# A change to a kernel

A Trainium2 kernel in raw Bass. Each change is traced through the code before it is run; then its result is given, and at the end why.

## The inputs

From the reference program:

~~~python
D_MODEL = 1024
BATCH = 1
SEQ = 256
DEPTH = 2
N_MIXERS = 2
N_GLA_LAYERS = (DEPTH + 1) // 2
N_SB_LAYERS = DEPTH // 2
D_FF = 2816
EPS = 1e-6
GLA_HEADS = 4
GLA_DK = D_MODEL // 2
GLA_DV = D_MODEL
GLA_HK = GLA_DK // GLA_HEADS
GLA_HV = GLA_DV // GLA_HEADS
GLA_GATE_RANK = 16
GLA_GATE_TAU = 16.0
GLA_CHUNK = 64
GLA_IN_COLS = GLA_DK + GLA_DK + GLA_DV + GLA_DV + GLA_GATE_RANK
SB_HEADS = 16
SB_HD = D_MODEL // SB_HEADS
SB_QBLOCK = 128
SB_IN_COLS = 3 * D_MODEL
DEPTH_2 = 1
N_META = 16
NORM_EPS = 1e-6
SSM_WIDTH = D_MODEL // 2
SSM_GROUP = 16
SSM_GROUPS = SSM_WIDTH // SSM_GROUP
SSM_STATE = 64
ML_WIDTH = D_MODEL
ML_HEADS = 4
ML_HEAD_DIM = ML_WIDTH // ML_HEADS
ML_CHUNK = 64
ML_CONV = 4
ML_QKV_BLOCK = 4
PEER_HEADS = 8
PEER_NKEYS = 128
PEER_EXPERTS = PEER_NKEYS * PEER_NKEYS
PEER_TOPK = 16
PEER_QDIM = 256
PEER_HALF = PEER_QDIM // 2
PEER_TOKEN_BLOCK = 256
IN_COLS = SSM_WIDTH + 2 * ML_WIDTH + 2 * D_MODEL
_drawn_inputs = setup_inputs
def setup_inputs(seed=0):
    out = dict(first_inputs(seed))
    for name, value in second_inputs(seed + 1).items():
        if name != "x":
            out[name + "_2"] = value
    return out
def setup_inputs(seed=0):
    import zlib
    import numpy as np
    out = dict(_drawn_inputs(seed))
    spreads = {}
    factors = {'ffn2_norm': 3.636,
     'gla_o_norm': 3.187,
     'ssm_a_re_2': 64.0,
     'ssm_a_im_2': 40.656,
     'ssm_log_dt_2': 42.64,
     'ssm_b_re_2': 51.456,
     'ssm_b_im_2': 51.44,
     'ssm_c_re_2': 53.32,
     'ssm_c_im_2': 53.64,
     'ssm_w_glu_2': 10.582,
     'ssm_b_glu_2': 178.587,
     'ml_conv_b_2': 3.092,
     'ml_norm_g_2': 4.697,
     'norm2_g_2': 5.113,
     'final_norm_g_2': 21.953,
     'ml_skip_2': 3.249}
    for name, (base, spread) in spreads.items():
        noise = np.random.default_rng([zlib.crc32(name.encode()), seed]).standard_normal(out[name].shape)
        drawn = base * np.exp(spread * noise) if base else spread * noise
        out[name] = __import__('jax').numpy.asarray(drawn.astype(out[name].dtype))
    for name, factor in factors.items():
        out[name] = (out[name] * factor).astype(out[name].dtype)
    return out
~~~

## The kernel

This version passes the check below. Parts that the changes do not touch are left out, as marked.

~~~python
from contextlib import ExitStack
import numpy as np
import concourse.bass as bass
from concourse import mybir
F32 = mybir.dt.float32
BF16 = mybir.dt.bfloat16
F32R = mybir.dt.float32r
U32 = mybir.dt.uint32
ACT = mybir.ActivationFunctionType
ALU = mybir.AluOpType
AX_X = mybir.AxisListType.X
P = 128
D = 1024
DC = D // P
SEQ = 256
META = 16
# ... lines 17 to 19 left out
GLA_H, GLA_K, GLA_V, GLA_RANK, GLA_C = 4, 128, 256, 16, 64
# ... lines 21 to 37 left out
PE_H, PE_K, PE_N = 8, 16, 128
HK = PE_H * PE_K
PE_SLOTS = 8
PE_EXP_AT = 5
PE_TILES_FIRST = 4
PE_TILE_AT = {n: PE_TILES_FIRST + i for i, n in enumerate((4, 9, 16, 23, 31, 38, 46, 53, 61, 68, 75, 82))}
# ... lines 44 to 79 left out
GAIN = {n: i for i, n in enumerate(
    ("ffn1_0", "mix_0", "ffn2_0", "ffn1_1", "mix_1", "ffn2_1", "final", "norm1", "norm2", "last"))}
class Counted:
    def __init__(self, sem):
        self.sem, self.n = sem, 0
    def __call__(self, ins):
        self.n += 1
        return ins.then_inc(self.sem, 1)
    def settle(self, eng):
        eng.wait_ge(self.sem, self.n)
# ... lines 90 to 92 left out
    def take(self, *dims):
        n = int(np.prod(dims))
        a = self.t[:, self.at:self.at + n]
        self.at += n
        assert self.at <= self.width, self.at
        if len(dims) == 2:
            a = a.rearrange("p (a b) -> p a b", b=dims[1])
        elif len(dims) == 3:
            a = a.rearrange("p (a b c) -> p a b c", b=dims[1], c=dims[2])
        elif len(dims) == 4:
            a = a.rearrange("p (a b c d) -> p a b c d", b=dims[1], c=dims[2], d=dims[3])
        return a
# ... lines 105 to 137 left out
    hi, lo = (p.rearrange("p (c m) -> p c m", c=kc) for p in parts_of(k, n))
# ... lines 139 to 148 left out
def mm_both(k, pe, n, bank, arrives=None, leaves=None):
    hi, lo = (p.rearrange("p (c m) -> p c m", c=DC) for p in parts_of(k, n))
    halves = k.ps[:, bank, :].rearrange("p (a t) -> p a t", a=2)
    for c in range(DC):
        if arrives is not None:
            pe.wait_ge(arrives[0], arrives[1] + c + 1)
        pe.matmul(halves, hi[:, c, :], k.xs[:, :, c, 0:SEQ], start=(c == 0), stop=False, skip_group_check=True)
# ... lines 156 to 160 left out
def refill(k, act, n, i=None):
# ... lines 162 to 170 left out
    act.activation(parts_of(k, m)[0], raw_slot(k, m), ACT.Copy).then_inc(k.hi_done, 1)
# ... lines 172 to 175 left out
def keep_warm(k, pe, count, bank=4, lo=0):
    for _ in range(count):
# ... lines 178 to 186 left out
def norm_act(k, act, r, e, x, gain, between=lambda: None, late_first=True, behind=lambda: None):
    if k.x_mode == "fed":
        for c in range(DC):
            act.wait_ge(*k.x_made[c])
            act.activation(k.xs[:, 0, c, 0:SEQ], k.x_chunk(c), ACT.Copy, scale=gain_col(k, gain, c)).then_inc(k.xh_ready, 1)
# ... lines 192 to 196 left out
    for i in range(4):
# ... lines 198 to 200 left out
        act.activation(k.sq[:, 2 * i:2 * i + 2, 0:SEQ] if i else sum_bank(k, 7), src, ACT.Square).then_inc(k.sq_ready, 1)
# ... lines 202 to 209 left out
    act.activation(k.rms[:, 0:SEQ], k.ps[:, 7, 0:SEQ], ACT.Sqrt, bias=k.eps, scale=1.0 / D).then_inc(k.rms_ready, 1)
# ... lines 211 to 214 left out
def copy_x(k, act, x):
    for h in range(2):
        act.activation(x[:, 4 * h:4 * h + 4, :], k.x_half(h), ACT.Copy).then_inc(k.x_copied, 1)
def mm_pair(k, pe, n0, outs, e, t0=0, T=SEQ):
    if k.x_mode == "projected":
        pe.wait_ge(k.xl_ready, DC * e + 2)
    for i, out in enumerate(outs):
        wait_packet(k, pe, n0 + i)
        hi, lo = (p.rearrange("p (c m) -> p c m", c=DC) for p in parts_of(k, n0 + i))
# ... lines 224 to 228 left out
    for i, out in enumerate(outs):
        hi = parts_of(k, n0 + i)[0].rearrange("p (c m) -> p c m", c=DC)
# ... lines 231 to 273 left out
def norm_rstd(k, dve, r, T=SEQ):
    dve.wait_ge(k.rms_ready, r + 1)
    k.dve(dve.reciprocal(k.rstd[:, 0:T], k.rms[:, 0:T]))
# ... lines 277 to 291 left out
def columns_act(k, act, q):
    act.wait_ge(k.col_ss, q + 1)
    act.activation(k.rcol, k.ps[:, 5:7, 0], ACT.Sqrt, bias=k.eps, scale=1.0 / D).then_inc(k.col_rms, 1)
def columns_dve(k, dve, q, ready=None):
    dve.wait_ge(k.col_rms, q + 1)
    if ready is None:
        k.dve(dve.reciprocal(k.rcol, k.rcol))
        k.dve.settle(dve)
    else:
        dve.reciprocal(k.rcol, k.rcol).then_inc(ready, 1)
# ... lines 302 to 305 left out
        k.dve_tiles += engs.count("D")
# ... lines 307 to 315 left out
def setup(k, block):
    @block.vector
    def _(dve):
        k.dve(dve.memset(k.eps, EPS))
        k.dve(dve.memset(k.eps_eps, EPS * EPS))
        k.dve(dve.memset(k.quarter, TWO_PI / 4))
        k.dve(dve.memset(k.ones, 1.0))
        k.dve(dve.memset(k.one_col, 1.0))
        k.dve(dve.memset(k.neg_ones, -1.0))
        k.dve(dve.memset(k.zero_bf, 0.0))
        k.dve(dve.memset(k.ones_row, 1.0))
    @block.gpsimd
    def _(pool):
        k.pool(pool.memset(k.ident, 1.0))
        k.pool(pool.memset(k.keep_ge, 1.0))
        k.pool(pool.memset(k.keep_gt, 1.0))
        k.pool(pool.memset(k.neg_tri, -1.0))
        k.pool(pool.memset(k.head_row, 1.0))
        k.pool(pool.memset(k.block4, 1.0))
        k.pool(pool.iota(k.iota16, pattern=[[0, 16], [1, 16]], base=0, channel_multiplier=0,
                         allow_small_or_imprecise_dtypes=True))
        k.pool.settle(pool)
        k.pool(pool.affine_select(out=k.ident, in_=k.ident, compare_op=ALU.is_equal, fill=0.0, base=0,
                                  pattern=[[1, P]], channel_multiplier=-1))
        k.pool(pool.affine_select(out=k.keep_ge, in_=k.keep_ge, compare_op=ALU.is_ge, fill=0.0, base=0,
                                  pattern=[[1, P]], channel_multiplier=-1))
        k.pool(pool.affine_select(out=k.keep_gt, in_=k.keep_gt, compare_op=ALU.is_gt, fill=0.0, base=0,
                                  pattern=[[1, P]], channel_multiplier=-1))
        k.pool(pool.affine_select(out=k.neg_tri, in_=k.neg_tri, compare_op=ALU.is_ge, fill=0.0, base=0,
                                  pattern=[[-1, P]], channel_multiplier=1))
        k.pool(pool.affine_select(out=k.head_row, in_=k.head_row, compare_op=ALU.is_equal, fill=0.0, base=0,
                                  pattern=[[1, ML_H], [0, P]], channel_multiplier=-1))
        k.pool(pool.affine_select(out=k.block4, in_=k.block4, compare_op=ALU.is_ge, fill=0.0, base=0,
                                  pattern=[[-4, 32]], channel_multiplier=1))
        k.pool.settle(pool)
        k.pool(pool.affine_select(out=k.block4, in_=k.block4, compare_op=ALU.is_ge, fill=0.0, base=3,
                                  pattern=[[4, 32]], channel_multiplier=-1))
    @block.gpsimd
    def _(pool):
        pool.engine_nop().then_inc(k.consts_made, 1)
# ... lines 356 to 364 left out
def weights_in(k, block, wstream):
    @block.sync
    def _(sp):
        (x_dst, x_src), (gain_dst, gain_src) = k.first_loads
        sp.dma_start(gain_dst, gain_src).then_inc(k.x_in, 16)
        sp.dma_start(k.raw[:, 0, :], wstream[0]).then_inc(k.landed[0], 16)
        sp.dma_start(x_dst, x_src).then_inc(k.x_in, 16)
        for n in range(1, RAW):
            sp.dma_start(k.raw[:, n, :], wstream[n]).then_inc(k.landed[n], 16)
        for dst, src in k.small_loads:
            sp.dma_start(dst, src).then_inc(k.small_in, 16)
        w0, p0 = AT["w_out"], AT["peer_q"]
        full = w0 // RAW
        assert w0 % RAW == 0
        with sp.Fori(1, full) as i:
            for s in range(RAW):
                sp.wait_ge(k.lo_done, (i - 1) * RAW + (s + 1))
                sp.dma_start(k.raw[:, s, :], wstream[bass.ds(i * RAW + s, 1)].rearrange("a p m -> p (a m)")
                             ).then_inc(k.landed[s], 16)
        sp.wait_ge(k.mix_ready, 3 * DC)
        for j in range(DC):
            sp.dma_start(k.w_last[:, j, :], wstream[w0 + j]).then_inc(k.last_in[j // 2], 16)
        sp.dma_start(query_slot(k, 14), wstream[p0 + 14]).then_inc(k.query_in[4], 16)
        for n in range(RAW):
            sp.wait_ge(k.lo_done, w0 + n - RAW + 1)
            sp.dma_start(query_slot(k, n), wstream[p0 + n]).then_inc(k.landed[n % RAW], 16)
        for j in range(2 * SPLIT):
            if j % 2 == 0:
                sp.wait_ge(k.tile_done, w0 - SPLIT + j // 2 + 1)
            sp.dma_start(query_slot(k, RAW + j), wstream[p0 + RAW + j]).then_inc(k.query_in[j // 2], 16)
        sp.dma_start(query_slot(k, 15), wstream[p0 + 15]).then_inc(k.query_in[5], 16)
def low_parts(k, block, first, last):
    @block.gpsimd
    def _(pool):
        def one(n, i=None):
            pool.wait_ge(k.hi_done, n + 1 if i is None else i * BODY + (n + 1))
            hi, lo = parts_of(k, n)
            pool.tensor_tensor(lo, raw_slot(k, n), hi.bitcast(F32), ALU.subtract).then_inc(k.lo_done, 1)
        turns = (last - first) // BODY
        if turns > 1:
            with pool.Fori(0, turns) as i:
                for j in range(BODY):
                    one(first + j, i)
        for n in range(first + BODY * turns if turns > 1 else first, last):
            one(n)
def s5_functions(k, act, part):
# ... lines 411 to 413 left out
    else:
# ... lines 415 to 418 left out
        act.activation(k.s5_half, k.s5_theta, ACT.Sin, scale=0.5).then_inc(k.s5_act, 1)
def s5_steps(k, dve):
# ... lines 421 to 452 left out
    yield n16, lambda: k.dve(dve.reciprocal(t[5], t[4]))
# ... lines 454 to 487 left out
    for p in range(S5_PARTS):
        c = slice(n * p, n * p + n)
        yield n * TOK, rounded(p, c)
        yield n * TOK, folded(p, c)
def s5_angles(k, act, first, last):
    act.wait_ge(k.s5_turns, 1)
    for c in range(first, min(last, S5_C)):
        act.activation(k.s5_es[:, c, :], k.s5_iota, ACT.Copy, scale=k.s5_tmp[0][:, c:c + 1]).then_inc(k.s5_angle, 1)
def s5_table(k, act, p):
# ... lines 497 to 501 left out
    act.activation(es, es, ACT.Sin, scale=-S5_TURN)
    act.activation(ec, ec, ACT.Sin, bias=k.quarter, scale=-S5_TURN).then_inc(k.s5_made, 1)
def feed_forward(k, block, q, gain, packet, at_end=lambda dve: None):
# ... lines 505 to 511 left out
    halves = lambda bank: k.ps[:, bank, :].rearrange("p (a t) -> p t a", a=2)
# ... lines 513 to 517 left out
    def _(act):
        def first_part(n):
            act.wait_ge(k.landed[n], 16)
            act.activation(parts_of(k, n)[0], raw_slot(k, n), ACT.Copy).then_inc(k.hi_done, 1)
        def first_high(c):
            act.activation(k.xs[:, 0, c, 0:SEQ], x[:, c, :], ACT.Copy, scale=gain_col(k, gain, c)).then_inc(k.xh_ready, 1)
        def first_parts():
            act.preload_act_table(ACT.Square)
# ... lines 526 to 555 left out
    def _(dve):
# ... lines 557 to 577 left out
        def one(b, f, n_gate, n_up, second=False):
# ... lines 579 to 584 left out
            dve.tensor_reduce(k.gate_t[:, b, :], halves(4 + b), AX_X, ALU.add).then_inc(k.gate_ready, 1)
# ... lines 586 to 588 left out
            dve.tensor_reduce(h, halves(6 + b), AX_X, ALU.add).then_inc(k.up_summed, 1)
# ... lines 590 to 613 left out
    def _(pe):
# ... lines 615 to 628 left out
        def down(b, n, wait, f, begin=False, stop=False):
# ... lines 630 to 660 left out
def add_projection(k, block, packet, ready, count, bank, gain, beside=(), by_chunk=False, beside_dve=lambda dve: None, whole=False, first=1):
    tiles = Tiles(k, ["D"] * 8)
# ... lines 663 to 668 left out
    def _(pe):
        for n in range(8):
            if n == 0:
                pe.wait_ge(ready, count - DC + first if by_chunk else count)
            wait_packet(k, pe, packet + n)
            arrives = (ready, count - DC) if n == 0 and by_chunk else None
            mm_both(k, pe, packet + n, bank[n], arrives, k.xs_free if n == 7 else None).then_inc(k.tile_done, 1)
    @block.scalar
    def _(act):
        def copy(n):
            act.wait_ge(k.dve_emptied, base + n + 1)
            if n >= 6:
                act.wait_ge(k.xl_ready, DC * e + n + 1)
            act.activation(k.x[:, n, META:TOK], tile(n), ACT.Copy).then_inc(k.x_copied, 1)
        def high(c):
            if c < DC - 1:
                act.wait_ge(k.xs_free, frees + c + 1)
            act.wait_ge(k.dve_emptied, base + c + 1)
            if whole:
                act.activation(k.over_xs[:, 0, c, 0:SEQ], tile(c), ACT.Copy, scale=gain_col(k, gain, c)
                               ).then_inc(k.xl_ready, 1)
                return
            act.activation(k.xs[:, 0, c, 0:SEQ], tile(c), ACT.Copy, scale=gain_col(k, gain, c)).then_inc(k.xh_ready, 1)
        for n in range(6):
            refill(k, act, packet + n)
            copy(n)
            for step in beside[n:n + 1]:
                step(act)
        for c in range(6):
            high(c)
        refill(k, act, packet + 6)
        high(6)
        high(7)
        copy(6)
        copy(7)
    @block.vector
    def _(dve):
        def add(n):
            dve.wait_ge(k.tile_done, packet + n + 1)
            k.dve(dve.tensor_tensor(k.x[:, n, META:TOK], k.ps[:, bank[n], SEQ:2 * SEQ], k.x[:, n, META:TOK], ALU.add))
            k.dve.settle(dve)
            dve.tensor_tensor(tile(n), tile(n), k.x[:, n, META:TOK], ALU.add).then_inc(k.dve_emptied, 1)
        def rest(c):
            dve.wait_ge(k.xh_ready, DC * e + c + 1)
            dve.scalar_tensor_tensor(out=k.xs[:, 1, c, 0:SEQ], in0=tile(c), scalar=gain_col(k, gain, c),
                                     in1=k.xs[:, 0, c, 0:SEQ].bitcast(F32), op0=ALU.mult, op1=ALU.subtract
                                     ).then_inc(k.xl_ready, 1)
        for n in range(7):
            add(n)
            if n == 1:
                beside_dve(dve)
        if whole:
            add(7)
            return
        for c in range(late):
            rest(c)
        add(7)
        for c in range(late, DC):
            rest(c)
    k.x_mode, k.late = "projected", packet + 7
def wide_packets(k, pe, n0, banks, free, lo=0, hi=4):
# ... lines 730 to 733 left out
        hi, lo = (p.rearrange("p (c m) -> p c m", c=2) for p in parts_of(k, n0 + j))
# ... lines 735 to 740 left out
def gated_linear_attention(k, block, gain):
# ... lines 742 to 748 left out
    take = k.arena.take
    H, B, C = GLA_H, GLA_B, GLA_C
# ... lines 751 to 765 left out
    rms = take(H, SEQ)
    wlr = sm["w_lr"].rearrange("p (c m) -> p c m", c=DC)
    tiles = Tiles(k, ["D"] * 20)
# ... lines 769 to 775 left out
    def _(act):
# ... lines 777 to 781 left out
        k.act(act.activation(az, az, ACT.Exp, scale=-1.0))
        k.act.settle(act)
        act.activation(az, az, ACT.Ln, bias=k.one_col).then_inc(k.gla_act, 1)
# ... lines 785 to 787 left out
        for h in range(H):
            for i in range(B):
                act.activation(eq[:, h, C * i:C * (i + 1)], cum[:, h, C * i:C * (i + 1)], ACT.Exp,
                               bias=down_[:, h, i:i + 1], scale=1.0 / 16)
                last = act.activation(ek[:, h, off[i]:off[i + 1]], cum[:, h, 0:C * (i + 1)], ACT.Exp,
                                      bias=up[:, h, i:i + 1], scale=-1.0 / 16)
# ... lines 794 to 796 left out
        def square(h):
            act.wait_ge(k.gla_o, h + 1)
            act.activation(osq[:, h, :], ps[:, 6 + h % 2, :], ACT.Square).then_inc(k.gla_sq, 1)
        def root(i):
            q = rms[:, 2 * i:2 * i + 2, :]
            act.wait_ge(k.gla_ss, i + 1)
            k.act(act.activation(q, ps[:, 4 + i, :].rearrange("p (a t) -> p a t", a=2), ACT.Ln,
                                 bias=k.eps, scale=1.0 / GLA_V))
            k.act.settle(act)
            act.activation(q, q, ACT.Exp, scale=-0.5).then_inc(k.gla_rms, 1)
# ... lines 807 to 813 left out
        def high(h):
            act.wait_ge(k.gla_normed, h + 1)
            act.wait_ge(k.tile_done, p0 + 24)
            act.activation(k.xs[:, 0, 2 * h:2 * h + 2, 0:SEQ], o[:, h, :].rearrange("p (e t) -> p e t", e=2), ACT.Copy
# ... lines 818 to 826 left out
    def _(dve):
# ... lines 828 to 901 left out
        def normed(h):
# ... lines 903 to 905 left out
            dve.tensor_tensor(oh, oh, bcast(rms[:, h, :], 2), ALU.mult).then_inc(k.gla_normed, 1)
# ... lines 907 to 933 left out
    def _(pe):
# ... lines 935 to 1008 left out
def gate_weights(k, dve):
    dve.wait_ge(k.w_if_in, 16)
    for m, name in enumerate(("wq", "wk", "wv")):
# ... lines 1012 to 1017 left out
    for i, m in enumerate((0, 2)):
# ... lines 1019 to 1021 left out
def stick_breaking(k, block, gain, ins):
# ... lines 1023 to 1029 left out
    take = k.arena.take
# ... lines 1031 to 1037 left out
    tiles = Tiles(k, ["D"] * 20)
# ... lines 1039 to 1047 left out
    def _(act):
        norm_act(k, act, r, e0, x, gain, between=lambda: s5_functions(k, act, 0))
        def softplus(p):
# ... lines 1051 to 1056 left out
            k.act(act.activation(a, a, ACT.Exp, scale=-1.0))
            k.act.settle(act)
            act.activation(a, a, ACT.Ln, bias=k.one_col).then_inc(k.sb_ln, 1)
# ... lines 1060 to 1076 left out
        for p in range(3, PAIRS + 1):
            if p == PAIRS // 2:
                act.wait_ge(k.gains_made, 1)
                act.dma_start(k.w_if, ins["w_if"]).then_inc(k.w_if_in, 16)
# ... lines 1081 to 1084 left out
    def _(dve):
# ... lines 1086 to 1139 left out
        for p in range(3, PAIRS + 2):
# ... lines 1141 to 1147 left out
            for _, step in tables[0:2] if p == 3 else tables[p - 2:p - 1]:
# ... lines 1149 to 1151 left out
    def _(pe):
# ... lines 1153 to 1230 left out
def between_act(k, act, r1, e, final):
# ... lines 1232 to 1234 left out
    act.activation(k.xs[:, 0, :, 0:META], k.meta_ps, ACT.Copy).then_inc(k.meta_high, 1)
    act.wait_ge(k.gains_made, 1)
    for c in range(DC):
        act.wait_ge(*k.x_made[c])
        act.activation(k.xs[:, 0, c, META:TOK], k.x_chunk(c), ACT.Copy, scale=k.both_gains[:, c:c + 1]).then_inc(k.xh_ready, 1)
    late_refill(k, act)
    for i in range(4):
        if i % 2 == 0:
            act.wait_ge(k.xl_ready, DC * e + 2 * i + 4)
        act.activation(k.sq[:, 2 * i:2 * i + 2, 0:SEQ] if i else sum_bank(k, 6), k.x_pair(i), ACT.Square
                       ).then_inc(k.sq_ready, 1)
    for c in range(DC):
        out = k.sq_gf[:, c, META:TOK] if c > 1 else sum_bank(k, 7)[:, c, :]
        i = act.activation(out, k.x_chunk(c), ACT.Square, scale=gains[:, final * DC + c:final * DC + c + 1])
# ... lines 1249 to 1252 left out
    act.activation(k.rms[:, META:TOK], k.ps[:, 6, 0:SEQ], ACT.Identity, bias=k.eps_eps, scale=EPS / D).then_inc(k.eps_part, 1)
    act.activation(k.rms_first, k.ps[:, 6, 0:SEQ], ACT.Sqrt, bias=k.eps, scale=1.0 / D).then_inc(k.rms_ready, 1)
    act.wait_ge(k.var_made, 1)
    act.activation(k.rms, k.rstd, ACT.Sqrt).then_inc(k.rms_ready, 1)
def between_pe(k, pe, r1):
    pe.wait_ge(k.meta_summed, 1)
    for n, (sq, t0, b) in enumerate(((k.sq, 0, 6), (k.sq_gf, META, 7))):
# ... lines 1260 to 1265 left out
def between_low(k, dve, e):
    k.dve(dve.memset(k.rms[:, 0:META], EPS))
# ... lines 1268 to 1275 left out
def between_rstd(k, dve, r1):
# ... lines 1277 to 1279 left out
    dve.scalar_tensor_tensor(out=k.rstd, in0=k.ps[:, 7, 0:TOK], scalar=1.0 / D, in1=k.rms, op0=ALU.mult, op1=ALU.add
                             ).then_inc(k.var_made, 1)
    dve.wait_ge(k.rms_ready, r1 + 2)
    k.dve(dve.reciprocal(k.rstd, k.rms))
    k.dve.settle(dve)
def input_and_states(k, block, final, gain):
# ... lines 1286 to 1290 left out
    take = k.arena.take
# ... lines 1292 to 1306 left out
    tiles = k.in_tiles = Tiles(k, ["D"] * 36)
# ... lines 1308 to 1314 left out
    def _(act):
        between_act(k, act, r, e0, final)
        for n in range(36):
            refill(k, act, p0 + n)
            if n in S5_SINES_AT:
                s5_table(k, act, S5_SINES_AT[n])
            if n == 3:
                act.wait_ge(k.dve_emptied, tiles.base[0] + 4)
                for to, at in ((0, P // 2), (P // 2, 0)):
                    act.dma_start(k.u_turned[to:to + P // 2], k.u[at:at + P // 2, 1:4, :]).then_inc(k.small_in, 16)
            c = n - CONV_AT
            if 0 <= c < DC:
                act.wait_ge(k.dve_emptied, tiles.base[0] + 4 + c + 1)
                if c >= 4:
                    act.wait_ge(k.ml_conv, c - 3)
                act.activation(k.xc[:, c, :], k.xm[:, c, 0:TOK], ACT.Identity, bias=sm["conv_b"][:, c:c + 1],
                               scale=cw[:, c, 0:1])
                for j in range(1, 4):
                    i = act.activation(k.taps[:, c % 4, j - 1, :], k.xm[:, c, j:j + TOK], ACT.Copy, scale=cw[:, c, j:j + 1])
                i.then_inc(k.ml_tap, 1)
            if n in SIGMOIDS_AT:
                lo = SIGMOIDS_AT[n]
                act.wait_ge(k.dve_emptied, tiles.base[0] + 12 + lo + DC)
                s = k.sig[:, lo:lo + DC, :]
                act.activation(s, s, ACT.Sigmoid).then_inc(k.sig_made, 1)
            c = 2 * (n - SILU_AT)
            if 0 <= c < DC:
                for i in range(c, c + 2):
                    act.wait_ge(k.ml_conv, i + 1)
                    act.activation(k.xc[:, i, :], k.xc[:, i, :], ACT.Silu).then_inc(k.ml_xc, 1)
        act.preload_act_table(ACT.Gelu_apprx_tanh)
        for j in range(4):
            act.wait_ge(k.s5_y, j + 1)
            act.activation(y[:, j, :], y[:, j, :], ACT.Gelu_apprx_tanh).then_inc(k.s5_gelu, 1)
    @block.vector
    def _(dve):
# ... lines 1351 to 1372 left out
        for c in range(S5_C):
# ... lines 1374 to 1395 left out
            p, seq = products[c % 4], slice(META, TOK)
# ... lines 1397 to 1405 left out
        k.dve(dve.reciprocal(k.rms_first, k.rms_first))
# ... lines 1407 to 1414 left out
    def _(pe):
# ... lines 1416 to 1434 left out
        def cu(j):
# ... lines 1436 to 1438 left out
            for i, w in enumerate((cre, cre, cim, cim)):
# ... lines 1440 to 1461 left out
def convolve(k, block, first, last):
    @block.gpsimd
    def _(pool):
# ... lines 1465 to 1502 left out
def mlstm(k, block):
    ps, sm = k.ps, k.small
    spans = ((0, P), (P, P), (2 * P, TOK - 2 * P))
    cols = ((0, SEQ), (SEQ, P + META), (SEQ + P + META, META))
# ... lines 1507 to 1509 left out
    take = k.arena.take
# ... lines 1511 to 1535 left out
    rms = old[:, 6 * SEQ:8 * SEQ].rearrange("p (b t) -> p b t", b=2)
    sT = dm
    part = lambda a, i, n=P: a[0:n, cols[i][0]:cols[i][0] + cols[i][1]]
    R = slice(0, ML_H)
    @block.scalar
    def _(act):
        act.wait_ge(k.s5_h, S5_C)
        def q_copied(c):
            act.wait_ge(k.ml_qkv, 2 * c + 1)
            act.activation(q_all[:, c, :], ps[:, (2 * c) % 4, 0:TOK], ACT.Copy).then_inc(k.act_emptied, 1)
        def vt_copied(s):
            n = spans[s][1]
            for half in range(2):
                act.wait_ge(k.ml_vt, 2 * s + half + 1)
                act.activation(vt[s][0:n, half * 512:(half + 1) * 512], ps[0:n, 4 + half, :], ACT.Copy).then_inc(k.ml_vtc, 1)
        act.wait_ge(k.ml_gate, 1)
        act.activation(g8[0:2 * ML_H, :], ps[0:2 * ML_H, 4, 0:TOK], ACT.Identity, bias=k.b_if[:, :]).then_inc(k.ml_act, 1)
# ... lines 1553 to 1558 left out
        k.act(act.activation(az[R, :], az[R, :], ACT.Exp, scale=-1.0))
        k.act.settle(act)
        act.activation(az[R, :], az[R, :], ACT.Ln, bias=k.one_col[R, :]).then_inc(k.ml_act, 1)
# ... lines 1562 to 1564 left out
        for j in range(4):
# ... lines 1566 to 1568 left out
            act.activation(yg[:, j, :], ps[:, glu_bank[j], 0:SEQ], ACT.Sigmoid, bias=sm["b_glu"][:, j:j + 1]
# ... lines 1570 to 1578 left out
        def decays(h):
# ... lines 1580 to 1583 left out
            for i, (lo, n) in enumerate(spans):
                act.activation(part(dm[:, b], i, n), ps[0:n, b, asks[i] - META:SEQ], ACT.Exp, bias=ccol[0:n, i, h:h + 1],
                               scale=-1.0)
            act.activation(em[:, b, :], ps[:, b, SEQ:2 * SEQ], ACT.Exp, scale=-1.0).then_inc(k.ml_exp, 1)
        def inverse(h):
# ... lines 1589 to 1592 left out
            act.activation(d, d, ACT.Exp, scale=-1.0).then_inc(k.ml_inv, 1)
        def root(h):
            q = rms[:, h % 2, :]
            act.wait_ge(k.ml_ss, h + 1)
            k.act(act.activation(q, ps[:, ss_bank[h], 0:SEQ], ACT.Ln, bias=k.eps, scale=1.0 / ML_D))
            k.act.settle(act)
            act.activation(q, q, ACT.Exp, scale=-0.5).then_inc(k.ml_rms, 1)
        def square(h):
# ... lines 1601 to 1603 left out
            act.activation(hsq[:, h % 2, :], ps[:, head_bank[h], :], ACT.Square).then_inc(k.ml_sq, 1)
        def high(h):
            act.wait_ge(k.ml_normed, h + 1)
            act.activation(k.xs[:, 0, 2 * h:2 * h + 2, 0:SEQ], ps[:, head_bank[h], :].rearrange("p (e t) -> p e t", e=2),
                           ACT.Copy).then_inc(k.ml_high, 1)
# ... lines 1609 to 1633 left out
    def _(dve):
# ... lines 1635 to 1670 left out
        for s, (lo, n) in enumerate(spans):
# ... lines 1672 to 1678 left out
        def weighted(h):
# ... lines 1680 to 1682 left out
            for i, (lo, n) in enumerate(spans):
# ... lines 1684 to 1691 left out
            two = cols[2][0]
# ... lines 1693 to 1712 left out
        def normed(h):
            dve.wait_ge(k.ml_rms, h + 1)
            o = ps[:, head_bank[h], :].rearrange("p (e t) -> p e t", e=2)
            for e in range(2):
                c = 2 * h + e
                k.dve(dve.scalar_tensor_tensor(out=o[:, e, :], in0=o[:, e, :], scalar=sm["ml_g"][:, c:c + 1],
                                               in1=rms[:, h % 2, :], op0=ALU.mult, op1=ALU.mult))
# ... lines 1720 to 1756 left out
    def _(pe):
# ... lines 1758 to 1814 left out
        for s, (lo, n) in enumerate(spans):
# ... lines 1816 to 1823 left out
        def scores(h):
# ... lines 1825 to 1828 left out
            for i, (lo, n) in enumerate(spans):
# ... lines 1830 to 1833 left out
        def weigh(o, lhs, b):
            for i, (lo, n) in enumerate(spans):
# ... lines 1836 to 1886 left out
def mix_out(k, block, ins):
# ... lines 1888 to 1893 left out
    def _(pe):
        def some(n, chunks):
            hi, lo = (p.rearrange("p (c m) -> p c m", c=DC) for p in parts_of(k, packet + n))
            for c in chunks:
                if c == 0:
                    wait_packet(k, pe, packet + n)
                if n == 0 and c % 2 == 0:
                    pe.wait_ge(k.mix_ready, sums - DC + c + 2)
                last = matmul3(pe, ps[:, bank[n], 0:SEQ], hi[:, c, :], lo[:, c, :], k.xs[:, 0, c, 0:SEQ], k.xs[:, 1, c, 0:SEQ],
                               c == 0, c == DC - 1, skip_group_check=True)
            if chunks[-1] == DC - 1:
                last.then_inc(k.tile_done, 1)
        some(0, (0, 1))
        k.last_squares()
        some(0, (2, 3))
        some(1, (0, 1, 2, 3))
        some(2, (0, 1, 2, 3))
        for n in range(3):
            some(n, (4, 5))
        for n in range(3):
            some(n, (6, 7))
        for n in range(3, 8):
            wait_packet(k, pe, packet + n)
            mm_packet(k, pe, packet + n, ps[:, bank[n], 0:SEQ]).then_inc(k.tile_done, 1)
    @block.scalar
    def _(act):
        act.dma_start(k.peer_gain, bcast_rows(ins["rows"], 0)).then_inc(k.rows_in, 16)
        act.dma_start(k.peer_keys, ins["keys"]).then_inc(k.keys_in, 16)
        for n in range(DC):
            refill(k, act, packet + n)
    @block.vector
    def _(dve):
        def total(n, lo=0, hi=SEQ):
            b, s = ps[:, bank[n], lo:hi], k.sig[:, 8 + n, lo:hi]
            k.dve(dve.tensor_tensor(b, b, k.sig[:, 16 + n, lo:hi], ALU.mult))
            k.dve.settle(dve)
            dve.tensor_tensor(s, b, s, ALU.add).then_inc(k.mix_ready, 1)
        dve.wait_ge(k.sig_made, 3)
        for n in range(DC):
            dve.wait_ge(k.tile_done, packet + n + 1)
            if n < DC - 1:
                total(n)
            else:
                total(n, 0, P)
                total(n, P, SEQ)
def peer(k, block, gain, ins, out):
# ... lines 1940 to 1945 left out
    T = (slice(0, P), slice(P, SEQ))
    area = lambda n, t: ps[:, 2 + n // 4, P * (n % 4):P * (n % 4 + 1)] if t else ps[:, 2 + n % 2, 0:P]
    take = k.arena.take
    NS = PE_SLOTS
    GROUPS = 2 * PE_H
    SLOTS = GROUPS * PE_K
# ... lines 1952 to 1955 left out
    ring = [take(2 * D) for _ in range(NS - 2)]
    k.sq = take(DC, TOK)
    ring = ring[4:] + ring[:4]
# ... lines 1959 to 1961 left out
    ring.insert(2, k.small_all[:, old:old + 2 * D])
    ring.insert(3, k.sq.rearrange("p c t -> p (c t)")[:, 0:2 * D])
# ... lines 1964 to 1968 left out
    wc = wk.rearrange("p a b -> p (a b)")
    val, idx, idf = take(2, PE_K), take(2, PE_K).bitcast(U32), take(2, PE_K)
    cv, ci = take(PE_K), take(PE_K).bitcast(U32)
    ab, abf, sel = take(2, PE_K).bitcast(U32), take(2, PE_K), take(2, PE_K)
    one = k.head_all
    gate, total = take(2, PE_K), take(2)
    ids = take(2, PE_K).bitcast(U32)
# ... lines 1976 to 1981 stand in the diff
    def acc(t):
        return ps[:, banks[t][0]:banks[t][1], :]
    def half_at(n, t):
        return ps[:, n % 2, (n // 2 * 2 + t) * P:(n // 2 * 2 + t + 1) * P]
    @block.scalar
    def _(act):
        def square(t, i):
            if t:
                act.wait_ge(k.col_ss, cq + 1)
            act.activation(sq[:, 2 * i:2 * i + 2, :], x[:, 2 * i:2 * i + 2, T[t]], ACT.Square).then_inc(k.sq_ready, 1)
        def scaled(t, c):
            act.wait_ge(k.dve_emptied, emptied + DC * t + c + 1)
            act.activation(k.over_xs[:, 0, c, T[t]], x[:, c, T[t]], ACT.Copy, scale=gain_col(k, gain, c)
                           ).then_inc(k.xl_ready, 1)
        def half(n, t):
# ... lines 1997 to 1999 left out
            act.activation(qT[:, n, T[t]], half_at(n, t), ACT.Copy).then_inc(k.act_emptied if t else k.pr_q, 1)
        def half_scores(h, t):
            act.wait_ge(*((k.pr_s, h + 7) if t else (k.pr_s0, h + 1)))
            act.activation(sc[:, t, h, :], ps[:, 4 + h, t * 256:(t + 1) * 256], ACT.Copy).then_inc(k.pr_sc, 1)
        def tile(n):
            act.wait_ge(*((k.pr_s, n // 2 - 3) if n >= 8 else (k.pr_s0, n // 2 - 1)))
            act.wait_ge(k.tile_done, p0 + order(n) + 1)
            act.activation(qT[:, n % 4, :], ps[:, n % 4, 0:SEQ], ACT.Copy).then_inc(k.act_emptied, 1)
        def scores(h):
            act.wait_ge(k.pr_s, h - 1)
            for t in range(2):
                act.activation(sc[:, t, h, :], ps[:, 4 + h % 2, t * 256:(t + 1) * 256], ACT.Copy).then_inc(k.pr_sc, 1)
        def columns(t):
            act.wait_ge(k.col_ss, cq + t + 1)
            act.activation(k.rcol[:, t:t + 1], ps[:, 5 - t, 0:1], ACT.Sqrt, bias=k.eps, scale=1.0 / D).then_inc(k.col_rms, 1)
        def exponentials(g):
            act.wait_ge(k.pr_g, g + 1)
            act.activation(gate[:, g % 2, :], gate[:, g % 2, :], ACT.Exp, scale=k.rcol[:, g // PE_H:g // PE_H + 1],
                           accum_out=total[:, g % 2:g % 2 + 1]
                           ).then_inc(k.pr_e, 1)
        def slot(n):
            g, b, s = n // PE_K, (n // PE_K) % 2, n % PE_K
            act.wait_ge(k.px_dot, n + 1)
            k.act(act.activation(acts[:, b, s:s + 1], dots[:, b, s:s + 1], ACT.Gelu_apprx_tanh))
            if s == 0:
                act.wait_ge(k.pr_gate, g + 1)
            k.act.settle(act)
            k.act(act.activation(w[:, b, s:s + 1], acts[:, b, s:s + 1], ACT.Copy, scale=gate[:, b, s:s + 1]))
            if n >= 4:
                act.wait_ge(k.px_free, n - 3)
            k.act.settle(act)
# ... lines 2031 to 2036 stand in the diff
                k.act(act.activation(sqs[:, i * 512:(i + 1) * 512], acc(t)[:, i, :], ACT.Square, accum_out=ssq[:, 2 * t + i:2 * t + i + 1]))
            k.act.settle(act)
            k.act(act.activation(rms[:, t:t + 1], ssq[:, 2 * t:2 * t + 1], ACT.Identity, bias=ssq[:, 2 * t + 1:2 * t + 2]))
# ... lines 2040 to 2049 stand in the diff
                square(0, c // 2 - 1)
        half(0, 0)
        half(1, 0)
        half_scores(0, 0)
        square(0, 3)
        act.preload_act_table(ACT.Sqrt)
        columns(0)
        half(2, 0)
# ... lines 2058 to 2062 left out
        for n in range(SLOTS):
# ... lines 2064 to 2067 left out
            g, s = n // PE_K, n % PE_K
# ... lines 2069 to 2078 left out
            if n == 7 * PE_K:
                act.wait_ge(k.tile_done, PACKETS)
                act.dma_start(last_row, bcast_rows(ins["rows"], 1)).then_inc(k.rows_in, 16)
            slot(n)
            if n < 2:
                for c in range(DC // 2 * n, DC // 2 * (n + 1)):
                    scaled(1, c)
            if g == PE_H and s == 3:
                finish(0)
# ... lines 2088 to 2096 stand in the diff
            pe.wait_ge(k.act_emptied, tiles.base[1] + order(n) + 1)
        def tile(n):
            if n >= 8:
                emptied_tile(n - 4)
            query_landed(k, pe, n)
            w = query_slot(k, n).rearrange("p (c m) -> p c m", c=DC)
            for c in range(DC):
                if n == 4:
# ... lines 2105 to 2108 left out
        def last_part(n, t, lo=0, hi=DC):
# ... lines 2110 to 2163 left out
                last = pe.transpose(ps[:, first + c // 4, (c % 4) * P:(c % 4 + 1) * P],
                                    x[:, c, t * P:(t + 1) * P], k.ident)
            last.then_inc(k.pr_t, 1)
        def begin(t):
            for b in range(*banks[t]):
                pe.matmul(ps[:, b, :], k.zero_bf[:, 0:P], k.zero_bf, start=True, stop=False, skip_group_check=True)
            for c in range(DC):
                pe.matmul(ps[:, banks[t][0] + c // 4, (c % 4) * P:(c % 4 + 1) * P], x[:, c, t * P:(t + 1) * P], k.ident,
# ... lines 2172 to 2177 stand in the diff
                last = pe.matmul(ps[:, banks[t][0] + i, :], diag[:, n % 4, :], ring[n % NS][:, D + i * 512:D + (i + 1) * 512],
                                 start=False, stop=ends, skip_group_check=True)
                if ends and i == 0:
                    last.then_inc(k.px_bank, 1)
            last.then_inc(k.px_free, 1)
        last_part(0, 0, 0, DC - 1)
        last_part(1, 0, 0, DC - 1)
# ... lines 2185 to 2205 left out
        for n in range(SLOTS):
# ... lines 2207 to 2219 left out
            if n == 6 * PE_K + PE_K // 2:
# ... lines 2221 to 2224 left out
    def _(pool):
        for n in range(SLOTS):
            g, b, s = n // PE_K, (n // PE_K) % 2, n % PE_K
            if s == 0:
                pool.wait_ge(k.px_ids, g + 3 if g else 1)
            if n in (1, 8):
                pool.wait_ge(k.px_ids, 2 if n == 1 else 3)
            if NS // 2 <= n < NS:
# ... lines 2233 to 2241 stand in the diff
            dve.wait_ge(*((k.tile_done, w0 + (n | 3) + 1) if t else (k.last_half, n + 1)))
            dve.tensor_tensor(x[:, n, T[t]], area(n, t), x[:, n, T[t]], ALU.add).then_inc(k.dve_emptied, 1)
        def squares(t, first, last):
            for i in range(first, last):
                dve.wait_ge(k.sq_ready, 4 * (r + t) + i + 1)
                step = dve.tensor_tensor(sq[:, 0:2, :], sq[:, 0:2, :], sq[:, 2 * i:2 * i + 2, :], ALU.add)
                if i < 3:
# ... lines 2249 to 2279 left out
        def experts(b, lo, hi, of=PE_K):
# ... lines 2281 to 2292 left out
            yield lambda: k.dve(dve.tensor_reduce(sel[:, :, lo:hi], o.rearrange("p (i a) b -> p i a b", i=2), AX_X, ALU.add))
            yield lambda: k.dve(dve.scalar_tensor_tensor(out=sel[:, 0, lo:hi], in0=sel[:, 0, lo:hi], scalar=float(PE_N),
                                                         in1=sel[:, 1, lo:hi], op0=ALU.mult, op1=ALU.add))
            yield lambda: dve.tensor_copy(ids[:, b, lo:hi], sel[:, 0, lo:hi]).then_inc(k.px_ids, 1)
        def apart(g):
            if g >= 2:
                dve.wait_ge(k.px_diag, PE_K * (g - 1))
            dve.tensor_scalar(gate[:, g % 2, :], cv, cv[:, 0:1], None, ALU.subtract).then_inc(k.pr_g, 1)
        def gated(g):
            b = g % 2
            def summed():
                dve.wait_ge(k.pr_e, g + 1)
                k.dve(dve.reciprocal(total[:, b:b + 1], total[:, b:b + 1]))
# ... lines 2306 to 2308 left out
        def route(g):
# ... lines 2310 to 2314 left out
            yield from experts(g % 2, 0, PE_K)
            yield from gated(g)
        def first_route():
# ... lines 2318 to 2330 left out
            yield lambda: k.dve(dve.tensor_copy(sel[:, :, 0:1], idx[:, :, 0:1]))
            yield lambda: k.dve(dve.scalar_tensor_tensor(out=sel[:, 0, 0:1], in0=sel[:, 0, 0:1], scalar=float(PE_N),
                                                         in1=sel[:, 1, 0:1], op0=ALU.mult, op1=ALU.add))
            yield lambda: dve.tensor_copy(ids[:, 0, 0:1], sel[:, 0, 0:1]).then_inc(k.px_ids, 1)
# ... lines 2335 to 2349 left out
            yield from experts(0, 8, PE_K)
        def inverse(t):
            dve.wait_ge(k.col_rms, cq + t + 1)
            dve.reciprocal(k.rcol[:, t:t + 1], k.rcol[:, t:t + 1]).then_inc(k.pr_rcol, 1)
            dve.wait_ge(k.pr_rcol, t + 1)
        def run(step):
            if step is not None:
                step()
                k.dve.settle(dve)
        def dot(n):
            t, b, s = n // (SLOTS // 2), (n // PE_K) % 2, n % PE_K
            dve.wait_ge(k.px_in[n % NS], 16 * (n // NS + 1))
# ... lines 2362 to 2367 stand in the diff
            k.dve(dve.reciprocal(rms[:, t:t + 1], rms[:, t:t + 1]))
            k.dve.settle(dve)
            for i in range(2):
# ... lines 2371 to 2376 stand in the diff
        hidden(0, 6)
        gates = list(gated(0))
        for step in gates:
            run(step)
        for g in range(GROUPS):
            steps = list(route(g + 1)) if g + 1 < GROUPS else []
            for s in range(PE_K):
                dot(g * PE_K + s)
                if g == 0 and s < 2:
                    for n in range(DC // 2 * s, DC // 2 * (s + 1)):
                        added(n, 1)
                if g * PE_K + s == PE_NORM_AT:
# ... lines 2389 to 2401 stand in the diff
    (k.lo_done, k.xl_ready, k.tile_done, k.hi_done, k.xh_ready, k.sq_ready, k.ss_ready,
     k.rms_ready, k.turned, k.col_ss, k.col_rms, k.dve_emptied, k.act_emptied, k.x_in,
     k.consts_made, k.small_in, k.gate_ready, k.silu_ready, k.up_made, k.h_made, k.h_high,
     k.h_ready, k.x_added, k.mix_ready, k.gains_made, k.eps_part, k.var_made, k.sig_made,
     k.rows_in, k.keys_in, k.stored) = (
        sem(n) for n in """lo_done xl_ready tile_done hi_done xh_ready sq_ready ss_ready rms_ready turned
        col_ss col_rms dve_emptied act_emptied x_in consts_made small_in gate_ready
        silu_ready up_made h_made h_high h_ready x_added mix_ready gains_made
        eps_part var_made sig_made rows_in keys_in stored""".split())
# ... lines 2411 to 2425 left out
    (k.pr_half, k.pr_q, k.pr_s0, k.pr_s, k.pr_sc, k.pr_rcol, k.pr_t, k.pr_ht, k.pr_g, k.pr_e, k.pr_gate, k.px_bank) = (
        sem(n) for n in """pr_half pr_q pr_s0 pr_s pr_sc pr_rcol pr_t pr_ht pr_g pr_e pr_gate px_bank""".split())
    (k.px_dot, k.px_diag, k.px_free, k.px_ids, k.px_rms, k.px_out) = (
        sem(n) for n in """px_dot px_diag px_free px_ids px_rms px_out""".split())
def build_program(nc, ins, out, upto=99, probe=None):
    with ExitStack() as ctx:
# ... lines 2432 to 2450 left out
        k.px_in = [ctx.enter_context(nc.semaphore(f"px_in{s}")) for s in range(PE_SLOTS)]
# ... lines 2452 to 2459 left out
        take = k.arena.take
# ... lines 2461 to 2463 left out
        k.rms, k.rstd, k.rcol = take(TOK), take(TOK), take(2)
# ... lines 2465 to 2467 left out
        k.head_all = take(2 * PE_K, PE_K)
# ... lines 2469 to 2471 left out
        k.eps, k.eps_eps, k.one_col, k.both_gains, k.quarter = take(1), take(1), take(1), take(DC), take(1)
        k.ones_row = take(TOK)
        k.s5_r, k.s5_sin, k.s5_cos, k.s5_cre, k.s5_cim = (take(S5_C) for _ in range(5))
        k.s5_dt, k.s5_ere, k.s5_theta, k.s5_half = (take(S5_C) for _ in range(4))
        k.s5_tmp = [take(S5_C) for _ in range(6)]
        g = SMALL["gains"][1]
        k.first_loads = [(k.x[:, :, META:TOK], ins["xT"]), (k.small_all[:, 0:g], ins["small"][:, 0:g])]
        k.small_loads = [
            (k.small_all[:, g:], ins["small"][:, g:]),
            (k.x[:, :, 0:META], ins["metaT"]),
            (k.w_gk2[:, :], ins["w_gk2"]),
            (k.b_if[:, :], ins["b_if"]),
# ... lines 2484 to 2490 left out
        block = ctx.enter_context(nc.Block())
        weights_in(k, block, ins["wstream"])
# ... lines 2493 to 2506 left out
        k.s5_big = [take(S5_C, 64) for _ in range(2)]
        k.w_if = k.arena.t[:, tables:tables + 3 * DC * 8 * ML_H].rearrange("p (m c j o) -> p m c j o", m=3, c=DC, j=4)
        k.s5_iota = k.gate_t.rearrange("p b t -> p (b t)")[:, 0:TOK]
        if upto >= 4:
            feed_forward(k, block, 2, GAIN["ffn1_1"], AT["ffn2"])
            stick_breaking(k, block, GAIN["mix_1"], ins)
# ... lines 2513 to 2540 left out
        if upto >= 8:
            mix_out(k, block, ins)
        if upto >= 9:
            peer(k, block, GAIN["norm2"], ins, out)
# ... lines 2545 to 2547 left out
def lay_out(a):
# ... lines 2549 to 2565 left out
    cols = 2 * GLA_H * GLA_K + 2 * D
    keys = a["peer_sub_keys_2"][0].reshape(16, PE_N, P).transpose(2, 0, 1)
    parts = [
        ffn("ffn1", 0), columns(gla_in[:, :D]), wide(gla_in[:, D:2 * D]), columns(gla_in[:, 2 * D:cols]), columns(a["gla_w_out"][0]), ffn("ffn2", 0),
# ... lines 2570 to 2595 left out
    small = {
        "gains": gains, "b_gk": feat(a["gla_b_gk"][0]), "o_norm": feat(a["gla_o_norm"][0]),
        "w_lr": chunks(gla_in[:, cols:]),
# ... lines 2599 to 2608 left out
    for n, (_, w) in SMALL.items():
# ... lines 2610 to 2614 left out
    return {
# ... lines 2616 to 2621 left out
        "uv_tab": np.concatenate([a["peer_u_2"][0], a["peer_v_2"][0]], 1),
    }
def kernel(**inputs):
# ... lines 2625 to 2628 left out
    ins = {n: nc.dram_tensor(n, v.shape, mybir.dt.from_np(v.dtype), kind="ExternalInput").ap()
           for n, v in arrays.items()}
    out = nc.dram_tensor("out", (SEQ, D), F32, kind="ExternalOutput").ap()
    build_program(nc, ins, out)
    r = run_bass_kernel_spmd(nc, [arrays], core_ids=[0])
    return r.results[0]["out"].reshape(1, SEQ, D)
~~~

## The check

Each version is built for the chip and then run in the instruction-level simulator with its race detector on. The run must end, and the outputs must be finite and agree with the reference within bounds. A version can fail by a data race, a semaphore race, a deadlock, NaN or inf, wrong values, a read of memory that it has not written, or a refusal by the build. The simulator fills memory that was never written with NaN and refuses most reads of bytes that still belong to an earlier tile.

## Change 1, to the kernel above

~~~diff
--- before.py
+++ after.py
@@ -1976,6 +1976,7 @@
     dots, acts, w = take(2, PE_K), take(2, PE_K), take(2, PE_K)
     diag = take(4, P)
     ssq, rms = take(4), take(2)
+    last_ids = take(2).bitcast(U32)
     last_row, res, sqs = k.raw[:, 1, :], k.raw[:, 2:4, :], k.raw[:, 4, :]
     banks = ((6, 8), (0, 2))
     flat = lambda a: a.rearrange("p a b -> p (a b)")
@@ -2031,6 +2032,18 @@
             act.activation(diag[:, n % 4, :], k.ident, ACT.Copy, scale=w[:, b, s:s + 1]).then_inc(k.px_diag, 1)
             if s == PE_EXP_AT and g + 1 < GROUPS:
                 exponentials(g + 1)
+        def finish_last():
+            for i in range(2):
+                act.wait_ge(*((k.px_bank, 2) if i == 0 else (k.px_free, SLOTS)))
+                act.activation(sqs[:, i * 512:(i + 1) * 512], acc(1)[:, i, :], ACT.Square, scale=D ** -0.5,
+                               accum_out=ssq[:, 2 + i:3 + i]).then_inc(k.px_rms, 1)
+            act.wait_ge(k.px_rms, 3)
+            act.wait_ge(k.px_out, 4)
+            act.activation(rms[:, 1:2], ssq[:, 3:4], ACT.Sqrt, bias=ssq[:, 2:3]).then_inc(k.px_rms, 1)
+            act.wait_ge(k.px_out, 6)
+            k.act(act.activation(res[:, 1, 512:D], res[:, 1, 512:D], ACT.Copy, scale=rms[:, 1:2]))
+            k.act.settle(act)
+            act.dma_start(out[P:2 * P, 512:D], res[:, 1, 512:D]).then_inc(k.stored, 16)
         def finish(t):
             for i in range(2):
                 act.wait_ge(*((k.px_bank, t + 1) if i == 0 else (k.px_free, (t + 1) * SLOTS // 2)))
@@ -2040,10 +2053,8 @@
             k.act.settle(act)
             act.activation(rms[:, t:t + 1], rms[:, t:t + 1], ACT.Sqrt, bias=k.eps, scale=1.0 / D).then_inc(k.px_rms, 1)
         def store(t):
-            halves = ((0, 512), (512, D)) if t else ((0, D),)
-            for i, (lo, hi) in enumerate(halves):
-                act.wait_ge(k.px_out, 2 * t + (i + 1 if t else 2))
-                act.dma_start(out[t * P:(t + 1) * P, lo:hi], res[:, t, lo:hi]).then_inc(k.stored, 16)
+            act.wait_ge(k.px_out, 2)
+            act.dma_start(out[t * P:(t + 1) * P, :], res[:, t, :]).then_inc(k.stored, 16)
         for c in range(DC):
             scaled(0, c)
             if c in (2, 4, 6):
@@ -2088,9 +2099,12 @@
             if g == PE_H and s == 7:
                 store(0)
         act.preload_act_table(ACT.Sqrt)
-        finish(1)
-        store(1)
+        finish_last()
         act.wait_ge(k.stored, 48)
+    @block.sync
+    def _(sp):
+        sp.wait_ge(k.px_out, 7)
+        sp.dma_start(out[P:2 * P, 0:512], res[:, 1, 0:512]).then_inc(k.stored, 16)
     @block.tensor
     def _(pe):
         def emptied_tile(n):
@@ -2172,6 +2186,8 @@
                           start=False, stop=False, skip_group_check=True)
         def slot(n):
             pe.wait_ge(k.px_diag, n + 1)
+            if n == SLOTS - 1:
+                pe.wait_ge(k.px_in[SLOTS % NS], 16 * (SLOTS // NS + 1))
             t = n // (SLOTS // 2)
             for i in range(2):
                 ends = n % (SLOTS // 2) == SLOTS // 2 - 1
@@ -2233,9 +2249,19 @@
                 pool.wait_ge(k.tile_done, w0 + 2 * (n - NS // 2) + 2)
             if n >= NS:
                 pool.wait_ge(k.px_free, n - NS + 1)
-            pool.indirect_dma_start(ring[n % NS], None, ins["uv_tab"],
-                                    bass.IndirectOffsetOnAxis(ap=ids[:, b, s:s + 1], axis=0)
-                                    ).then_inc(k.px_in[n % NS], 16)
+            if n < SLOTS - 1:
+                pool.indirect_dma_start(ring[n % NS], None, ins["uv_tab"],
+                                        bass.IndirectOffsetOnAxis(ap=ids[:, b, s:s + 1], axis=0)
+                                        ).then_inc(k.px_in[n % NS], 16)
+            else:
+                pool.wait_ge(k.px_ids, GROUPS + 3)
+                halves = ins["uv_tab"].rearrange("n (i d) -> (n i) d", i=2)
+                pool.indirect_dma_start(ring[n % NS][:, 0:D], None, halves,
+                                        bass.IndirectOffsetOnAxis(ap=last_ids[:, 0:1], axis=0)
+                                        ).then_inc(k.px_in[n % NS], 16)
+                pool.indirect_dma_start(ring[n % NS][:, D:2 * D], None, halves,
+                                        bass.IndirectOffsetOnAxis(ap=last_ids[:, 1:2], axis=0)
+                                        ).then_inc(k.px_in[SLOTS % NS], 16)
     @block.vector
     def _(dve):
         def added(n, t):
@@ -2362,6 +2388,11 @@
             u = ring[n % NS][:, 0:D]
             dve.tensor_tensor_reduce(u, u, ht[t], 1.0, 0.0, ALU.mult, ALU.add, dots[:, b, s:s + 1]
                                      ).then_inc(k.px_dot, 1)
+        pair = sel[:, :, 0:1].rearrange("p a b -> p (a b)")
+        last_halves = (
+            lambda: [k.dve(dve.tensor_scalar(sel[:, i, 0:1], sel[:, 0, PE_K - 1:PE_K], 2.0, float(i), ALU.mult, ALU.add))
+                     for i in range(2)],
+            lambda: dve.tensor_copy(last_ids, pair).then_inc(k.px_ids, 1))
         def finish(t):
             dve.wait_ge(k.rows_in, 32)
             dve.wait_ge(k.px_rms, t + 1)
@@ -2371,6 +2402,18 @@
                 cols = slice(i * 512, (i + 1) * 512)
                 dve.scalar_tensor_tensor(out=res[:, t, cols], in0=acc(t)[:, i, :], scalar=rms[:, t:t + 1],
                                          in1=last_row[:, cols], op0=ALU.mult, op1=ALU.mult).then_inc(k.px_out, 1)
+        def finish_last():
+            for i in range(2):
+                cols = slice(i * 512, (i + 1) * 512)
+                dve.wait_ge(*((k.px_bank, 2) if i == 0 else (k.px_free, SLOTS)))
+                dve.tensor_tensor(res[:, 1, cols], acc(1)[:, i, :], last_row[:, cols], ALU.mult).then_inc(k.px_out, 1)
+                if i == 0:
+                    dve.wait_ge(k.px_rms, 2)
+                    dve.tensor_tensor(ssq[:, 2:3], ssq[:, 2:3], k.eps, ALU.add).then_inc(k.px_out, 1)
+            dve.wait_ge(k.px_rms, 4)
+            dve.reciprocal(rms[:, 1:2], rms[:, 1:2]).then_inc(k.px_out, 1)
+            dve.wait_ge(k.px_out, 6)
+            dve.tensor_scalar(res[:, 1, 0:512], res[:, 1, 0:512], rms[:, 1:2], None, ALU.mult).then_inc(k.px_out, 1)
         for step in first_route():
             run(step)
         dve.wait_ge(k.rows_in, 16)
@@ -2389,13 +2432,15 @@
                     squares(1, 1, 4)
                 if g * PE_K + s == PE_NORM_AT + 2:
                     inverse(1)
+                if g == GROUPS - 1 and s < 2:
+                    run(last_halves[s])
                 for step in steps[2 * s:2 * s + 2] if s < PE_K - 1 else steps[2 * s:]:
                     run(step)
                 if g == PE_H - 1 and s == 8:
                     hidden(1, 2)
                 if g == PE_H and s == 5:
                     finish(0)
-        finish(1)
+        finish_last()
 class Shared:
     pass
 def name_semaphores(k, sem):
~~~

### Trace

1. The hunks in order.
 - `last_ids = take(2)` adds 8 bytes per partition.
 - ACT gains `finish_last`, using banks 0 and 1, `ssq`, `rms`, `res`, `px_rms`, `px_out` and `stored`.
 - `store` becomes tile 0 only.
 - The ACT tail calls `finish_last()`, and a sync block stores columns 0:512.
 - PE slot 255 waits additionally on `k.px_in[SLOTS % NS]`.
 - Pool splits the gather of n=255 into two, with different semaphores.
 - DVE gains `last_halves`, which writes `sel`, `last_ids` and `px_ids`.
 - DVE gains `finish_last`.
 - `run(last_halves[s])` is placed at g=15, s=0 and 1, and the tail is replaced.

2. Indices. `SLOTS` = 16*16 = 256, `GROUPS` = 16, `NS` = 8. `last_halves` runs after dot(240) and dot(241). The group 15 ids were made by route(15) during g=14, and `steps` is empty at g=15. Could `sel[:, 0, 15]` be overwritten before use? The two tensor_scalars write `sel[:, i, 0:1]` and read column 15, so it survives. They give 2*id and 2*id+1. The view `"n (i d) -> (n i) d"` turns each 2048-wide row into two 1024-wide rows, U then V. Values stay below 2^24, so fp32 is exact. `run` settles between the two steps.

3. `px_ids`. Group g waits for g+3, so group 15 needs 18, which agrees with three increments for the first group plus fifteen more. The new copy makes 19 = `GROUPS + 3`. All printed increments come from DVE, in order. `last_ids` is written before that increment, so both gathers read written bytes.

4. Gather n=255. Pool first waits `px_free` >= 248, meaning PE slots 0 to 247 are finished, so ring slot 7 (last used by n=247) is free. The U half adds 16 to `px_in[7]`. Its earlier users are n=7,...,247, 31 of them, giving 496; then 512, which is what dot(255) waits for: 16*(31+1). dot(247) precedes slot 247 through `px_dot` and `px_diag`, so that reuse is ordered.

5. The V half adds 16 to `px_in[256 % 8]` = `px_in[0]`. Users of `px_in[0]` are n=0,8,...,248, 32 gathers, total 512, and the new one makes 528. PE at n=255 waits for 16*(32+1) = 528, so that total is right. dot(248) waits for `16 * (248 // 8 + 1)` = 512. Is that wait ordered before the V half can increment? Pool's waits before it are `px_free` >= 248 and `px_ids` >= 19. The first reaches back through PE slot 247, `px_diag` 248, ACT slot 247 and `px_dot` 248, which is dot(247). The second reaches back to dot(241). Neither contains dot(248) or the landing of gather 248.

6. Checking the rule for a normal reuse: n=8 waits `px_free` >= 1, so PE slot 0, diag 0 and dot(0), whose wait on `px_in[0]` for 16 is then past. A middle one, n=128, waits `px_free` >= 121, so dot(120) and its wait for 256 are past. For the V half the corresponding condition would be `px_free` >= 249; only 248 is held. Thus gather 248 (from 496 to 512) and the V half (16 more) can be in flight together. Could the shared Pool queue order them? The Trainium skill's DMA page says DMAs through one queue are not ordered in completion. It warns of exactly this case: two DMAs in flight sharing one semaphore, where the later one's early engine completions fill the count. With 496 plus ten increments from gather 248 and six from the V half, dot(248) passes at 512 while row 248 is partly stale. Gather 248 may be issued as soon as `px_free` reaches 241, and each gather moves 1 MiB, so overlap is reachable. The wait can be met by different increments.

7. `px_rms`. finish(0) leaves 1. The ACT squares make 2 and 3, the Sqrt makes 4. DVE waits for 2, then for 4. `px_out`: finish(0) leaves 2; DVE makes 3, 4, 5, 6, 7. ACT waits for 4 and 6, sync waits for 7. Is there a cycle? ACT's Sqrt needs 4, which needs only the first square; the reciprocal needs the Sqrt; the rest follows. None.

8. Values at the end. scale D^-0.5 inside Square gives sum/D; `ssq[2]` gains EPS on DVE after the first square, and Sqrt adds `ssq[3]`. Scaling by the reciprocal after multiplying by `last_row` is the same formula. DVE writes `ssq[:, 2:3]` while ACT may write `ssq[:, 3:4]`, which are disjoint. The two halves of `res` are scaled by different engines after `px_out` 6. `last_row` was waited for in finish(0) through `rows_in` 32.

9. PSUM at the end. `banks[1]` = (0, 2). ACT's Square and DVE's tensor_tensor both wait for `px_bank` 2 and then read `acc(1)[:, 0, :]`, bank 0, all quadrants; the same happens in bank 1 after `px_free` 256. Does a line separate them? The old DVE finish waited for `px_rms` after both squares. The new one issues its multiply before `px_rms` 2. The skill's PSUM page counts a ScalarE read against a VectorE read in one bank and quadrant as a collision. This is a second fault, met after the last slot.

10. `stored`: one store of tile 0 and two halves make 48, and only the full total is awaited. Sync and ACT store different columns.

11. Ranking. The shared `px_in[0]` is met at slot 248, when dot(248)'s wait for 512 is not ordered with the V half's increment. The bank 0 and 1 reads come later, at the tail, and would appear as a bank conflict if the semaphore fault were passed over. The forecast is a semaphore race, with the PSUM conflict as the alternative.

Verdict before the run: it fails with a semaphore race (chance of passing: 9 in 100).

### Result

The version failed with a semaphore race.

~~~text
SemaphoreRace: Pool (I-13237) increments semaphore 242:px_in0 from 512 to 528 and is not ordered after DVE (I-14649)'s wait for it >= 512, which can be met by Pool (I-13205) (incremented it to 512) and also by this update: on hardware the wait may pass after either.
~~~

## Trying a fix

Steps 5 and 6 found this: I-13205 is gather 248, which takes `px_in0` from 496 to 512. I-13237 is the V half, going to 528. I-14649 is the wait of `dot(248)`. A Pool wait for `px_dot` 249 supplies the missing order; step 9's bank sharing is mended too.

~~~diff
--- before.py
+++ after.py
@@ -2260,4 +2260,5 @@
                                         bass.IndirectOffsetOnAxis(ap=last_ids[:, 0:1], axis=0)
                                         ).then_inc(k.px_in[n % NS], 16)
+                pool.wait_ge(k.px_dot, SLOTS - NS + 1)
                 pool.indirect_dma_start(ring[n % NS][:, D:2 * D], None, halves,
                                         bass.IndirectOffsetOnAxis(ap=last_ids[:, 1:2], axis=0)
@@ -2406,8 +2407,7 @@
             for i in range(2):
                 cols = slice(i * 512, (i + 1) * 512)
-                dve.wait_ge(*((k.px_bank, 2) if i == 0 else (k.px_free, SLOTS)))
+                dve.wait_ge(k.px_rms, 2 + i)
                 dve.tensor_tensor(res[:, 1, cols], acc(1)[:, i, :], last_row[:, cols], ALU.mult).then_inc(k.px_out, 1)
                 if i == 0:
-                    dve.wait_ge(k.px_rms, 2)
                     dve.tensor_tensor(ssq[:, 2:3], ssq[:, 2:3], k.eps, ALU.add).then_inc(k.px_out, 1)
             dve.wait_ge(k.px_rms, 4)
~~~

`dot(248)` raises `px_dot` to 249 only after its wait for 512 has passed, so the V half then increments safely. That dot needs only gather 248, already issued, so no cycle arises. At the tail each DVE multiply now follows ACT's Square of the same bank; the squares need no `px_out`, so counts 2, 3 and 4 still arrive. No semaphore is added. The remaining risk is a hidden fault in the split gather or the final values. Chance of passing: 84 in 100.

The patched version passed the check.

The run confirms that the wait for `px_dot` 249 satisfies the semaphore check; the patched version was not run on a chip. It cures the fault by delaying only the V half until `dot(248)` is done. The two DVE tail edits separate the bank reads of step 9, but no run tested them alone. They give up the overlap of ACT's `Square` with DVE's multiply in one bank.

## Why change 1 failed

For a wait for at least a count, an increment that it did not count but that could help meet it in place of one that it counted must be ordered after the wait, or after the increments that it counted. The message states the unmet order. Before the change, `pool.wait_ge(k.px_free, n - NS + 1)` protected every reuse of `px_in[n % NS]`, because the increment belonged to that same slot. Step 6 gives the harm that a chip can meet.

The trace in hindsight. The forecast of a semaphore race was right. Step 6 decided it: Pool holds `px_free` 248, where 249 would reach `dot(248)`.

Step 9's second fault was not reported. By the collision rule of the Trainium skill's PSUM page it is real in the code: ACT's `Square` and DVE's multiply read banks 0 and 1 with nothing ordering them. The patched version orders each multiply after the `Square` of its bank, so its pass does not show whether the checker would have reported the fault.

To carry over. When a split gather borrows a neighbouring ring slot's semaphore, check that the added DMA's increment is ordered after each wait on that semaphore that does not count it, or after the increments that such a wait counts; correct totals and a free destination buffer do not give that order.
